# Transformer block with two attention branches and a mixture of experts

A Trainium2 kernel in Tile, and a series of changes to it. Each change is traced through the code, then its result is given.

The kernel normalises the input and meta tokens, transposes them into high and low fp32r parts (`uH`, `uL`), and projects them with weights that `take` hands out in the order in which `setup` queued them. Branch A builds stick-breaking weights in `a_weights`, branch B builds softmax weights over latent keys under a top-k mask, and `attend` turns either into a value product by transposing the weights on TensorE and accumulating in one PSUM bank. The branches are projected up, gated, summed and projected out, and followed by routed experts whose rows are gathered and scattered through DRAM. Most large SBUF tiles come from a few shared tags, with 27 `R`, 8 `W`, 4 `P`, 4 `A` and 6 `H` slots. Tracked dependences and slot releases order the engines; the printed code sets no semaphore.

## The inputs

The reference program's inputs, by name, type and shape:

~~~text
x: float32 [1, 512, 1024]
meta_tokens: float32 [16, 1024]
norm_mix_g: float32 [1, 1024]
w_in: float32 [1, 1024, 4824]
w_uk: float32 [1, 8, 128, 48]
w_uv: float32 [1, 8, 128, 64]
w_up_a: float32 [1, 512, 1024]
w_up_b: float32 [1, 512, 1024]
w_o: float32 [1, 1024, 1024]
norm_ffn_g: float32 [1, 1024]
w_group: float32 [1, 1024, 4]
b_group: float32 [1, 4]
w_router: float32 [1, 1024, 32]
b_router: float32 [1, 32]
w1: float32 [1, 32, 1024, 512]
w3: float32 [1, 32, 1024, 512]
w2: float32 [1, 32, 512, 1024]
norm_final_g: float32 [1024]
~~~

## The kernel

This version passes the check below. Parts that the changes do not touch are left out, as marked.

~~~python
from contextlib import ExitStack
import numpy as np
import concourse.bass as bass
import concourse.tile as tile
from concourse import mybir
from concourse._compat import with_exitstack
F32 = mybir.dt.float32
F32R = mybir.dt.float32r
F16 = mybir.dt.float16
BF16 = mybir.dt.bfloat16
I32 = mybir.dt.int32
U32 = mybir.dt.uint32
AF = mybir.ActivationFunctionType
ALU = mybir.AluOpType
AX = mybir.AxisListType
D = 1024
T = 512
NM = 16
NK = T + NM
NB = 4
NHEAD = 8
HD = 64
NE = 32
DE = 512
EPS = 1e-6
NEG = -1e30
SLOT = 4224
CAP = 64
MAX_OV = 16
O_QA, O_KA, O_VA, O_QB, O_CKV, O_QI, O_KI, O_GA, O_GB = 0, 512, 1024, 1536, 2048, 2192, 2704, 2776, 3800
# ... lines 31 to 57 left out
def halves(n):
    return [(0, n)] if n <= 512 else [(0, n // 2), (n // 2, n)]
class Body:
    def __init__(self, ctx, tc, aps):
# ... lines 62 to 64 left out
        self.cp = ent(tc.tile_pool(name="cp", bufs=1))
        self.big = ent(tc.tile_pool(name="big", bufs=1))
        self.sm = ent(tc.tile_pool(name="sm", bufs=2))
        self.ps = ent(tc.tile_pool(name="ps", bufs=1, space=bass.MemoryType.PSUM))
        self.dr = ent(tc.tile_pool(name="dr", bufs=1, space=bass.MemoryType.DRAM))
# ... lines 70 to 74 left out
    def nm(self, s):
        self.n += 1
        return f"{s}{self.n}"
    def R(self, shape, dt=F32, s="r"):
        return self.big.tile(shape, dt, name=self.nm(s), tag="R", bufs=self.NR)
    def W(self, shape, dt=F32R, s="w"):
        return self.big.tile(shape, dt, name=self.nm(s), tag="W", bufs=self.NW)
    def P(self, shape, dt=F32, s="p"):
        return self.big.tile(shape, dt, name=self.nm(s), tag="P", bufs=self.NP)
    def A(self, shape, dt=F32, s="a"):
        return self.big.tile(shape, dt, name=self.nm(s), tag="A", bufs=self.NA)
    def H(self, shape, dt=F32, s="h"):
        return self.big.tile(shape, dt, name=self.nm(s), tag="H", bufs=self.NH)
    NR, NW, NP, NA, NH = 27, 8, 4, 4, 6
    def mm(self):
        return self.ps.tile([128, 512], F32, name=self.nm("mm"), tag="mm", bufs=5)
    def tr(self):
        return self.ps.tile([128, 512], F32, name=self.nm("tr"), tag="tr", bufs=2)
    def av(self):
        return self.ps.tile([128, 512], F32, name=self.nm("av"), tag="av", bufs=1)
    def S(self, shape, dt=F32, s="s", bufs=2, tag=None):
        return self.sm.tile(shape, dt, name=self.nm(s), tag=tag or s, bufs=bufs)
    def C(self, shape, dt=F32, s="c"):
        return self.cp.tile(shape, dt, name=self.nm(s), tag=self.nm(s), bufs=1)
    def queue(self, shape, *pieces):
        self.loads.append((shape, pieces))
    def run_ahead(self, n=None):
        want = min(len(self.loads), self.taken + (self.ahead if n is None else n))
        while len(self.issued) < want:
            shape, pieces = self.loads[len(self.issued)]
            t = self.R(shape, F32, "raw")
            for dst, src in pieces:
                self.nc.sync.dma_start(dst(t), src)
            self.issued.append(t)
    def take(self):
        self.run_ahead(max(self.ahead, 1))
        t = self.issued[self.taken]
        self.issued[self.taken] = None
        self.taken += 1
        self.run_ahead()
        return t
    def split(self, raw, n=None, eng=None):
        shape = [128] + list(raw.shape[1:])
        hi, lo = self.W(shape), self.W(shape)
        r, h, l = raw, hi, lo
        if n is not None:
            r, h, l = raw[:, :, :n], hi[:, :, :n], lo[:, :, :n]
        self.nc.scalar.activation(h, r, AF.Copy)
        (eng or self.nc.vector).tensor_tensor(l, r, h.bitcast(F32), ALU.subtract)
        return hi, lo
    def pair_split(self, hi, lo, src, scale=None):
        if scale is None:
            self.nc.scalar.activation(hi, src, AF.Copy)
            self.nc.vector.tensor_tensor(lo, src, hi.bitcast(F32), ALU.subtract)
        else:
            self.nc.scalar.activation(hi, src, AF.Copy, scale=scale)
            self.nc.vector.scalar_tensor_tensor(lo, src, scale, hi.bitcast(F32), op0=ALU.mult, op1=ALU.subtract)
    def setup(self):
        nc, a = self.nc, self.a
        cs = self.C([128, C_N], F32, "const")
        nc.scalar.dma_start(cs, a["consts"])
        self.cs = cs
        self.idt = cs[:, C_ID:C_ID + 128]
        self.idb = self.C([128, 128], BF16, "idb")
        nc.vector.tensor_copy(self.idb, self.idt)
        self.maskb = self.C([128, 128], BF16, "maskb")
        nc.vector.tensor_copy(self.maskb, cs[:, C_MASK:C_MASK + 128])
        self.srope = self.C([128, 128], F32R, "srope")
        nc.vector.tensor_copy(self.srope, cs[:, C_ROPE:C_ROPE + 128])
        self.nhalf = self.C([128, 1], F32, "nhalf")
        nc.gpsimd.memset(self.nhalf, -0.5)
        self.gat = [self.dr.tile([128, 8, 512], F32, name=f"gate{i}", tag=f"gate{i}") for i in range(2)]
        self.u2d = self.dr.tile([T, D], F32, name="u2d", tag="u2d")
        self.y2d = self.dr.tile([2 * T, D], F32, name="y2d", tag="y2d")
        win = a["w_in"].rearrange("(c p) n -> p c n", p=128)
        def unit(*cols):
            for kh in range(2):
                pc, at = [], 0
                for c0, n in cols:
                    pc.append((lambda t, at=at, n=n: t[:, :, at:at + n],
                               win[:, 4 * kh:4 * kh + 4, c0:c0 + n]))
                    at += n
                self.queue([128, 4, 256], *pc)
        def unit128(c0):
            self.queue([128, 8, 128], (lambda t: t, win[:, :, c0:c0 + 128]))
        unit((O_CKV, 144), (O_KI, 72))
        unit((O_QI, 256))
        unit((O_QI + 256, 256))
        unit((O_VA, 256))
        unit((O_VA + 256, 256))
        self.gate_n = 0
        for g in range(4):
            if g == 0:
                unit128(O_QA)
                unit128(O_KA)
            if g < 3:
                unit128(O_QA + 128 * (g + 1))
                unit128(O_KA + 128 * (g + 1))
            else:
                unit((O_QB, 256))
                unit((O_QB + 256, 256))
            for i in range(4 * g, 4 * g + 4):
                unit128((O_GA if i < 8 else O_GB) + 128 * (i % 8))
        for w in ("w_up_a", "w_up_b"):
            v = a[w].rearrange("(c p) n -> p c n", p=128)
            for nh in range(2):
                for kp in range(2):
                    self.queue([128, 2, 512], (lambda t: t, v[:, 2 * kp:2 * kp + 2, 512 * nh:512 * nh + 512]))
        v = a["w_o"].rearrange("(c p) n -> p c n", p=128)
        for nh in range(2):
            for kp in range(4):
                self.queue([128, 2, 512], (lambda t: t, v[:, 2 * kp:2 * kp + 2, 512 * nh:512 * nh + 512]))
        self.expert_at = len(self.loads)
        pcs = [self.expert_pieces(a["w1"][e], a["w3"][e], a["w2"][e]) for e in range(NE)]
        for e in range(NE + 1):
            seq = pcs[e][:4] if e < NE else []
            seq = seq + (pcs[e - 1][8:] if e > 0 else []) + (pcs[e][4:8] if e < NE else [])
            for shape, src in seq:
                self.queue(shape, (lambda t: t, src))
    def expert_pieces(self, w1, w3, w2):
        r = []
        for w in (w1, w3):
            v = w.rearrange("(p c) f -> p c f", p=128)
            for g in range(4):
                r.append(([128, 2, 512], v[:, 2 * g:2 * g + 2, :]))
        v = w2.rearrange("(p c) f -> p c f", p=128)
        for g in range(4):
            r.append(([128, 1, 1024], v[:, g:g + 1, :]))
        return r
    def rstd(self, x, rows=128):
        nc = self.nc
        junk = self.A([128, D], F32, "junk")
        ss = self.S([128, 1], F32, "ss")
        nc.scalar.activation(junk[:rows], x, AF.Square, accum_out=ss[:rows])
        ms = self.S([128, 1], F32, "ms")
        nc.vector.tensor_scalar(ms[:rows], ss[:rows], 1.0 / D, EPS, op0=ALU.mult, op1=ALU.add)
        rs = self.S([128, 1], F32, "rs")
        nc.gpsimd.tensor_tensor(rs[:rows], ms[:rows], self.nhalf[:rows], ALU.pow)
        return rs
    def stage_u(self):
        nc, a = self.nc, self.a
        self.uH = [self.R([128, 2, NK], F32R, "uH") for _ in range(4)]
        self.uL = [self.R([128, 2, NK], F32R, "uL") for _ in range(4)]
        xs = []
        xm = self.P([128, D], F32, "xm")
        nc.scalar.dma_start(xm[:NM], a["meta_tokens"])
        for b in range(NB):
            t = self.R([128, D], F32, "x")
            nc.sync.dma_start(t, a["x"][128 * b:128 * b + 128])
            xs.append(t)
            if b == 0:
                gb = self.P([128, D], F32, "gmix")
                nc.scalar.dma_start(gb, a["norm_mix_g"].partition_broadcast(128))
            self.run_ahead(1 if b == 1 else 0)
        for b in range(NB + 1):
            x, rows = (xs[b], 128) if b < NB else (xm, NM)
            rs = self.rstd(x[:rows], rows)
            xn = x
            nc.vector.scalar_tensor_tensor(xn[:rows], x[:rows], rs[:rows, 0:1], gb[:rows], op0=ALU.mult, op1=ALU.mult)
            if b < NB:
                for q in range(2):
                    p = self.tr()
                    for i in range(4):
                        nc.tensor.transpose(p[:, 128 * i:128 * i + 128], xn[:, 512 * q + 128 * i:512 * q + 128 * i + 128], self.idt)
                    for i in range(2):
                        c0 = NM + 128 * b
                        self.pair_split(self.uH[2 * q + i][:, :, c0:c0 + 128], self.uL[2 * q + i][:, :, c0:c0 + 128],
                                        p[:, 256 * i:256 * i + 256].rearrange("p (c n) -> p c n", c=2))
            else:
                p = self.tr()
                for i in range(8):
                    nc.tensor.transpose(p[:, 16 * i:16 * i + 16], xn[:NM, 128 * i:128 * i + 128], self.idt[:NM, :NM])
                for i in range(4):
                    self.pair_split(self.uH[i][:, :, 0:NM], self.uL[i][:, :, 0:NM],
                                    p[:, 32 * i:32 * i + 32].rearrange("p (c n) -> p c n", c=2))
        self.umH = self.R([128, 8, 128], F32R, "umH")
        self.umL = self.R([128, 8, 128], F32R, "umL")
        for um, u in ((self.umH, self.uH), (self.umL, self.uL)):
            nc.vector.memset(um.bitcast(F32), 0.0)
            for i in range(4):
                nc.vector.tensor_copy(um[:, 2 * i:2 * i + 2].rearrange("p c (r m) -> p c r m", r=4)[:, :, :, 0:NM],
                                      u[i][:, :, 0:NM].bitcast(F32).unsqueeze(2).to_broadcast([128, 2, 4, NM]))
    def ust(self, c, b):
        if b < NB:
            cols = slice(NM + 128 * b, NM + 128 * b + 128)
            return self.uH[c // 2][:, c % 2, cols], self.uL[c // 2][:, c % 2, cols]
        return self.umH[:, c, :], self.umL[:, c, :]
    def proj_nat(self, blocks, n, evac):
        nc = self.nc
        w = [self.split(self.take(), n if n < 256 else None) for _ in range(2)]
        for i, b in enumerate(blocks):
            if i % 2 == 0:
                pt = self.mm()
            o = pt[:, 256 * (i % 2):256 * (i % 2) + n]
            for c in range(8):
                hi, lo = w[c // 4]
                sh, sl = self.ust(c, b)
                for k, (s, m) in enumerate(((sh, hi), (sh, lo), (sl, hi))):
                    nc.tensor.matmul(o, s, m[:, c % 4, :n], start=(c == 0 and k == 0), stop=(c == 7 and k == 2))
            evac(b, o)
    def proj_t(self, evac, keys=False, eng=None):
        nc = self.nc
        hi, lo = self.split(self.take(), eng=eng)
        for x0, x1 in [(0, 264), (264, 528)] if keys else [(NM, NK)]:
            p = self.mm()
            for c in range(8):
                uh, ul = self.uH[c // 2][:, c % 2, x0:x1], self.uL[c // 2][:, c % 2, x0:x1]
                for k, (s, m) in enumerate(((hi, uh), (hi, ul), (lo, uh))):
                    nc.tensor.matmul(p[:, :x1 - x0], s[:, c, :], m, start=(c == 0 and k == 0), stop=(c == 7 and k == 2))
            evac(x0, x1, p[:, :x1 - x0])
    def rope(self, o1, o2, x1, x2, cos, sin, shape):
# ... lines 286 to 291 left out
        v = [i[:, :n].rearrange(f"p ({' '.join(names)}) -> p {' '.join(names)}", **kw) for i in t]
        nc.gpsimd.tensor_tensor(v[0], x1, cos, ALU.mult)
        nc.gpsimd.tensor_tensor(v[1], x2, sin, ALU.mult)
        nc.gpsimd.tensor_tensor(v[2], x2, cos, ALU.mult)
        nc.gpsimd.tensor_tensor(v[3], x1, sin, ALU.mult)
        nc.vector.tensor_tensor(o1, v[0], v[1], ALU.subtract)
        nc.vector.tensor_tensor(o2, v[2], v[3], ALU.add)
    def cossin(self, b0, nb):
        r = []
        for c in (C_COS, C_SIN):
            r.append(self.cs[:, c + 8 * b0:c + 8 * (b0 + nb)].rearrange("p (b f) -> p b f", b=nb))
        return r
    def stage_c(self):
        nc = self.nc
        cn = self.P([128, 4, 216], F32, "cn")
        cm = self.H([128, 1, 216], F32, "cm")
        self.wi = self.C([128, 4, 8], F32, "wi")
        def evac(b, p):
            nc.scalar.activation(cn[:, b, :] if b < NB else cm[:, 0, :], p, AF.Copy)
        self.proj_nat(list(range(5)), 216, evac)
        nc.vector.tensor_copy(self.wi, cn[:, :, 208:216])
        xt = self.P([128, 4, 2, 128], F32, "xt")
        xtm = self.H([128, 1, 2, 128], F32, "xtm")
        for c, x, b0, nb in ((cn, xt, 0, 4), (cm, xtm, 4, 1)):
            nc.gpsimd.memset(x[:, :, 0, :], 0.0)
            cos, sin = self.cossin(b0, nb)
            kr, ki = c[:, :, 128:144], c[:, :, 144:208]
            k2 = x[:, :, 0, 0:64].rearrange("p b (r f) -> p b r f", r=2)
            i2 = x[:, :, 1, :].rearrange("p b (r f) -> p b r f", r=2)
            for src, dst in ((kr, k2), (ki, i2)):
                y = self.S([128, 4, 16], F32, "ropey")
                self.rope(y[:, :nb, 0:8], y[:, :nb, 8:16], src[:, :, 0:8], src[:, :, 8:16], cos, sin, [128, nb, 8])
                nc.vector.tensor_copy(dst[:, :, :, 0:16], y[:, :nb].unsqueeze(2).to_broadcast([128, nb, 2, 16]))
            for bb in range(nb):
                nc.vector.tensor_copy(i2[:, bb, :, 16:64], ki[:, bb, 16:64].unsqueeze(1).to_broadcast([128, 2, 48]))
        self.kr = self.R([128, NK], F32R, "kr")
        self.kiHL = self.R([128, 2, NK], F32R, "kiHL")
        self.ckv = self.R([128, 2, NK], F32R, "ckv")
        self.ckm = self.C([128, 2, 128], F32R, "ckm")
        for j in range(3):
            p, pm = self.tr(), self.tr()
            src = [xt[:, b, j, :] if j < 2 else cn[:, b, 0:128] for b in range(4)]
            sm_ = xtm[:, 0, j, :] if j < 2 else cm[:, 0, 0:128]
            for b in range(4):
                nc.tensor.transpose(p[:, 128 * b:128 * b + 128], src[b], self.idt)
            nc.tensor.transpose(pm[:, 0:128], sm_, self.idt)
            for q, c0, n in ((p, NM, T), (pm, 0, NM)):
                if j == 0:
                    nc.scalar.activation(self.kr[:, c0:c0 + n], q[:, :n], AF.Copy)
                    nc.vector.tensor_tensor(self.kr[32:64, c0:c0 + n], q[32:64, :n], self.kr[32:64, c0:c0 + n].bitcast(F32), ALU.subtract)
                else:
                    t = self.kiHL if j == 1 else self.ckv
                    self.pair_split(t[:, 0, c0:c0 + n], t[:, 1, c0:c0 + n], q[:, :n])
            if j == 2:
                self.pair_split(self.ckm[:, 0, :], self.ckm[:, 1, :], pm[:, 0:128])
    def nat_q(self):
        nc = self.nc
        t = [self.P([128, 2, 512], F32, "nat") for _ in range(2)]
        for u in range(2):
            self.proj_nat(list(range(4)), 256, lambda b, p: nc.scalar.activation(
                t[b // 2][:, b % 2, 256 * u:256 * u + 256], p, AF.Copy))
        for i in range(2):
            for bb in range(2):
                x = t[i][:, bb].rearrange("p (h f) -> p h f", h=8)
                cos, sin = self.cossin(2 * i + bb, 1)
                self.rope(x[:, :, 0:8], x[:, :, 8:16], x[:, :, 0:8], x[:, :, 8:16],
                          cos.to_broadcast([128, 8, 8]), sin.to_broadcast([128, 8, 8]), [128, 8, 8])
        return t
    def q_pair_from_nat(self, t, g, scale):
        p = self.tr()
        for b in range(4):
            self.nc.tensor.transpose(p[:, 128 * b:128 * b + 128], t[b // 2][:, b % 2, 128 * g:128 * g + 128], self.idt)
        return self.q_pair(p, scale)
    def q_pair(self, p, scale):
        q = self.P([128, 2, 512], F32R, "Q")
        self.pair_split(q[0:64, 0], q[64:128, 0], p[0:64], scale) if False else None
        nc = self.nc
        for i, (s, d) in enumerate(((slice(0, 64), slice(64, 128)), (slice(64, 128), slice(0, 64)))):
            nc.scalar.activation(q[s, i], p[s], AF.Copy, scale=scale)
            nc.vector.scalar_tensor_tensor(q[d, i], p[s], scale, q[s, i].bitcast(F32), op0=ALU.mult, op1=ALU.subtract)
        return q
    def logits(self, q, i, j, hl, diag=False):
        nc = self.nc
        r = []
        nk = NM + 128 * (j + 1)
        for x0, x1 in halves(nk):
            p = self.mm()
            st = q[:, i, 128 * j:128 * j + 128]
            d = diag and x1 == nk
            nc.tensor.matmul(p[:, :x1 - x0], st, hl[:, 0, x0:x1], start=True, stop=False)
            nc.tensor.matmul(p[:, :x1 - x0], st, hl[:, 1, x0:x1], start=False, stop=not d)
            if d:
                nc.tensor.matmul(p[:, x1 - x0 - 128:x1 - x0], self.idb, self.maskb, start=False, stop=True)
            r.append((x0, x1, p[:, :x1 - x0]))
        return r
    OFF = [0, 144, 416, 816]
    def stage_scores(self):
        nc = self.nc
        self.sc = self.C([128, 1344], F32, "score")
        nat = self.nat_q()
        for g in range(4):
            q = self.q_pair_from_nat(nat, g, 1.0)
            for i in range(2):
                h = 2 * g + i
                for j in range(4):
                    for x0, x1, p in self.logits(q, i, j, self.kiHL):
                        r = self.H([128, 400], F32, "relu")
                        nc.scalar.activation(r[:, :x1 - x0], p, AF.Relu)
                        o = self.sc[:, self.OFF[j] + x0:self.OFF[j] + x1]
                        w = self.wi[:, j, h:h + 1]
                        if h == 0:
                            nc.vector.tensor_scalar(o, r[:, :x1 - x0], w, 0.0, op0=ALU.mult, op1=ALU.add)
                        else:
                            nc.vector.scalar_tensor_tensor(o, r[:, :x1 - x0], w, o, op0=ALU.mult, op1=ALU.add)
        for j in range(4):
            o = self.OFF[j] + NM + 128 * j + 64
            nc.gpsimd.memset(self.sc[0:64, o:o + 64], -3.0e38)
    def stage_topk(self, j):
        nc = self.nc
        nk = self.WID[j]
        w = self.sc[:, self.OFF[j]:self.OFF[j] + nk]
        if j == 0:
            nc.vector.tensor_scalar(w, w, -1.0, None, op0=ALU.mult)
            back = w[:, ::-1]
            for r in range((nk - 128) // 8):
                m8 = self.S([128, 8], F32, "m8")
                nc.vector.max(m8, back)
                nc.vector.match_replace(back, m8, back, -3.4e38)
            nc.vector.tensor_scalar(w, w, -3.2e38, NEG, op0=ALU.is_lt, op1=ALU.mult)
        else:
            for r in range(16):
                m8 = self.S([128, 8], F32, "m8")
                nc.vector.max(m8, w)
                nc.vector.match_replace(w, m8, w, -3.4e38)
            nc.vector.tensor_scalar(w, w, -3.2e38, NEG, op0=ALU.is_gt, op1=ALU.mult)
        nc.gpsimd.memset(w[0:64, nk - 64:nk], NEG)
    def v_tiles(self):
        v = [self.R([128, 8, 128], F32R, "V") for _ in range(4)]
        vm = self.R([128, 8, 128], F32R, "VM")
        self.nc.gpsimd.memset(vm.bitcast(F32), 0.0)
        return v, vm
    def v_put(self, v, vm, b, p, h0, nh):
        src = p.rearrange("p (h f) -> p h f", h=nh)
        if b < NB:
            self.pair_split(v[b][:, h0:h0 + nh, 0:64], v[b][:, h0:h0 + nh, 64:128], src)
        else:
            for par in range(2):
                rows = slice(64 * par, 64 * par + 64)
                t = vm[rows, h0:h0 + nh, :].rearrange("p (g r) f -> p g r f", r=2)[:, :, par, :]
                s = src[rows].rearrange("p (g r) f -> p g r f", r=2)[:, :, par, :]
                self.pair_split(t[:, :, 0:64], t[:, :, 64:128], s)
    def attend(self, a, v, vm, g, ym, yout):
        nc = self.nc
        am = self.H([128, 4, 128], F32, "am")
        nc.gpsimd.memset(am, 0.0)
        for j in range(4):
            nc.gpsimd.tensor_copy(am[:, j].rearrange("p (i r m) -> p i r m", i=2, r=2)[:, :, :, 0:NM],
                                  a[j][:, :, 0:NM].unsqueeze(2).to_broadcast([128, 2, 2, NM]))
        pm = self.tr()
        for j in range(4):
            nc.tensor.transpose(pm[:, 128 * j:128 * j + 128], am[:, j], self.idt)
        mt = self.H([128, 512], F32R, "mt")
        nc.scalar.activation(mt, pm, AF.Copy)
        for r in (32, 96):
            nc.vector.tensor_tensor(mt[r:r + 32], pm[r:r + 32], mt[r:r + 32].bitcast(F32), ALU.subtract)
        yf = self.H([128, 512], F32, "yf")
        for i in range(2):
            h = 2 * g + i
            o = self.av()
            nc.tensor.matmul(o, vm[:, h, :], mt, start=True, stop=False)
            for kt in range(4):
                n = 128 * (4 - kt)
                p = self.tr()
                for j in range(kt, 4):
                    nc.tensor.transpose(p[:, 128 * (j - kt):128 * (j - kt) + 128],
                                        a[j][:, i, NM + 128 * kt:NM + 128 * kt + 128], self.idt)
                t = self.A([128, 2, 512], F32R, "aT")
                self.pair_split(t[:, 0, :n], t[:, 1, :n], p[:, :n])
                for s in range(2):
                    nc.tensor.matmul(o[:, 128 * kt:], v[kt][:, h, :], t[:, s, :n],
                                     start=False, stop=(kt == 3 and s == 1))
            top, bot = (slice(0, 64), slice(64, 128)) if i == 0 else (slice(64, 128), slice(0, 64))
            tmp = self.H([128, 512], F32, "yt")
            nc.scalar.activation(tmp[top], o[bot], AF.Copy)
            nc.vector.tensor_tensor(yf[top], o[top], tmp[top], ALU.add)
        y = self.R([128, 2, 512], F32R, ym)
        self.pair_split(y[:, 0], y[:, 1], yf)
        yout.append(y)
    def gate_unit(self):
        u = self.gate_n
        self.gate_n += 1
        nc = self.nc
        def evac(x0, x1, p):
            s = self.H([128, 512], F32, "gst")
            nc.scalar.activation(s, p, AF.Copy)
            nc.scalar.dma_start(self.gat[u // 8][:, u % 8, :], s)
        self.proj_t(evac, eng=nc.gpsimd)
    def a_values(self):
        v, vm = self.v_tiles()
        for u in range(2):
            self.proj_nat(list(range(5)), 256, lambda b, p: self.v_put(v, vm, b, p, 4 * u, 4))
        self.va = v, vm
        self.ya = []
    def a_qk(self):
        nc = self.nc
        qs = []
        self.proj_t(lambda x0, x1, p: qs.append(self.q_pair(p, 0.125)))
        hl = [self.R([128, 2, NK], F32R, "HL") for _ in range(2)]
        def evk(x0, x1, p):
            for i in range(2):
                s = slice(64 * i, 64 * i + 64)
                for d in (s, slice(64 - 64 * i, 128 - 64 * i)):
                    nc.scalar.activation(hl[i][d, 0, x0:x1], p[s], AF.Copy)
                for d in (s, slice(64 - 64 * i, 128 - 64 * i)):
                    nc.vector.tensor_tensor(hl[i][d, 1, x0:x1], p[s], hl[i][s, 0, x0:x1].bitcast(F32), ALU.subtract)
        self.proj_t(evk, keys=True)
        return qs[0], hl
    WID = [NM + 128 * (j + 1) for j in range(4)]
    PLACE = {3: (0, 0), 2: (1, 0), 1: (2, 0), 0: (2, 544)}
    LEN = [1056, 800, 832]
    def view(self, t, j):
        k, o = self.PLACE[j]
        return t[k][:, o:o + 2 * self.WID[j]].rearrange("p (i n) -> p i n", i=2)
    def a_weights(self, q, hl):
        nc = self.nc
        tl = [self.R([128, 1056], F32, "Z") for _ in range(3)]
        te = [self.R([128, 1056], F32, "E") for _ in range(3)]
        n = self.LEN
        for j in (3, 2, 1, 0):
            for i in range(2):
                for x0, x1, p in self.logits(q, i, j, hl[i], diag=True):
                    nc.scalar.activation(self.view(tl, j)[:, i, x0:x1], p, AF.Copy)
            k = self.PLACE[j][0]
            if j != 1:
                nc.gpsimd.tensor_scalar(te[k][:, :n[k]], tl[k][:, :n[k]], 40.0, None, op0=ALU.min)
        for k in range(3):
            nc.scalar.activation(te[k][:, :n[k]], te[k][:, :n[k]], AF.Exp)
        for k in range(3):
            nc.scalar.activation(te[k][:, :n[k]], te[k][:, :n[k]], AF.Ln, bias=1.0)
        for j in (3, 2, 1, 0):
            k = self.PLACE[j][0]
            if j != 0:
                z, e = tl[k][:, :n[k]], te[k][:, :n[k]]
                nc.vector.tensor_tensor(e, z, e, ALU.max)
            for i in range(2):
                e = self.view(te, j)[:, i, ::-1]
                nc.vector.tensor_tensor_scan(e, e, e, 0.0, ALU.add, ALU.max)
            if j != 1:
                z, e = tl[k][:, :n[k]], te[k][:, :n[k]]
                nc.gpsimd.tensor_tensor(z, z, e, ALU.subtract)
                nc.scalar.activation(z, z, AF.Exp)
        return [self.view(tl, j) for j in range(4)]
    def b_values(self):
        nc, a = self.nc, self.a
        uv = self.A([128, 8, 64], F32, "uv")
        nc.scalar.dma_start(uv, a["w_uv"].rearrange("h c d -> c h d"))
        uvr = self.R([128, 2, 512], F32R, "uvr")
        self.pair_split(uvr[:, 0], uvr[:, 1], uv.rearrange("p h d -> p (h d)"))
        v, vm = self.v_tiles()
        for b in range(5):
            p = self.mm()
            if b < 4:
                s = [self.ckv[:, k, NM + 128 * b:NM + 128 * b + 128] for k in range(2)]
            else:
                s = [self.ckm[:, k, :] for k in range(2)]
            for k, (x, y) in enumerate(((0, 0), (0, 1), (1, 0))):
                nc.tensor.matmul(p, s[x], uvr[:, y], start=(k == 0), stop=(k == 2))
            self.v_put(v, vm, b, p, 0, 8)
        self.vb = v, vm
        self.yb = []
    def b_keys(self):
        nc, a = self.nc, self.a
        uk = self.A([128, 8, 128], F32, "uk")
        nc.gpsimd.memset(uk, 0.0)
        for r in range(2):
            nc.scalar.dma_start(uk[:, :, 64 * r + 16:64 * r + 64], a["w_uk"].rearrange("h c n -> c h n"))
        self.uk = self.R([128, 8, 128], F32R, "ukH"), self.R([128, 8, 128], F32R, "ukL")
        self.pair_split(self.uk[0], self.uk[1], uk)
    def b_weights(self, nat, g):
        nc = self.nc
        ukH, ukL = self.uk
        q = self.q_pair_from_nat(nat, g, 0.125)
        hls = []
        for i in range(2):
            h = 2 * g + i
            hl = self.R([128, 2, NK], F32R, "HL")
            for x0, x1 in halves(NK):
                p = self.mm()[:, :x1 - x0]
                nc.tensor.matmul(p, ukH[:, h], self.ckv[:, 0, x0:x1], start=True, stop=False)
                nc.tensor.matmul(p, ukH[:, h], self.ckv[:, 1, x0:x1], start=False, stop=False)
                nc.tensor.matmul(p, ukL[:, h], self.ckv[:, 0, x0:x1], start=False, stop=False)
                nc.tensor.matmul(p, self.srope, self.kr[:, x0:x1], start=False, stop=True)
                self.pair_split(hl[:, 0, x0:x1], hl[:, 1, x0:x1], p)
            hls.append(hl)
        tl = [self.R([128, 1056], F32, "L") for _ in range(3)]
        for i in range(2):
            mx = self.S([128, 8], F32, "mx")
            for j in (3, 2, 1, 0):
                for k, (x0, x1, p) in enumerate(self.logits(q, i, j, hls[i])):
                    bias = self.sc[:, self.OFF[j] + x0:self.OFF[j] + x1]
                    c = j if k == 0 else 4
                    nc.vector.tensor_tensor_reduce(self.view(tl, j)[:, i, x0:x1], p, bias, 1.0, -3.0e38, ALU.add, ALU.max, mx[:, c:c + 1])
            nc.vector.tensor_tensor(mx[:, 3:4], mx[:, 3:4], mx[:, 4:5], ALU.max)
            nm = self.S([128, 4], F32, "nmx")
            nc.vector.tensor_scalar(nm, mx[:, 0:4], -1.0, None, op0=ALU.mult)
            sm_ = self.S([128, 4], F32, "smx")
            for j in (3, 2, 1, 0):
                w = self.view(tl, j)[:, i]
                nc.scalar.activation(w, w, AF.Exp, bias=nm[:, j:j + 1], accum_out=sm_[:, j:j + 1])
            rc = self.S([128, 4], F32, "rcx")
            nc.vector.reciprocal(rc, sm_)
            for j in (3, 2, 1, 0):
                w = self.view(tl, j)[:, i]
                nc.vector.tensor_scalar(w, w, rc[:, j:j + 1], None, op0=ALU.mult)
        return [self.view(tl, j) for j in range(4)]
    def gate_load(self, br):
        gt = []
        for q in range(4):
            t = self.R([128, 2, 512], F32, "gate")
            self.nc.scalar.dma_start(t, self.gat[br][:, 2 * q:2 * q + 2, :])
            gt.append(t)
        for t in gt:
            self.nc.scalar.activation(t, t, AF.Sigmoid)
        return gt
    def up_half(self, br, nh):
        nc = self.nc
        if br == 1 and nh == 0:
            self.zH, self.zL = [], []
        y = self.yb if br else self.ya
        w = [self.split(self.take()) for _ in range(2)]
        for d in range(4):
            dd = 4 * nh + d
            p = self.mm()
            for c in range(4):
                hi, lo = w[c // 2]
                wh, wl = hi[:, c % 2, 128 * d:128 * d + 128], lo[:, c % 2, 128 * d:128 * d + 128]
                for k, (s, m) in enumerate(((wh, 0), (wh, 1), (wl, 0))):
                    nc.tensor.matmul(p, s, y[c][:, m, :], start=(c == 0 and k == 0), stop=(c == 3 and k == 2))
            g = self.gt[br][dd // 2][:, dd % 2, :]
            nc.vector.tensor_tensor(g, p, g, ALU.mult)
            if br == 1:
                o = self.gt[0][dd // 2][:, dd % 2, :]
                nc.gpsimd.tensor_tensor(o, o, g, ALU.add)
                if dd % 2 == 0:
                    self.zH.append(self.R([128, 2, 512], F32R, "zH"))
                    self.zL.append(self.R([128, 2, 512], F32R, "zL"))
                self.pair_split(self.zH[dd // 2][:, dd % 2, :], self.zL[dd // 2][:, dd % 2, :], o)
# ... lines 639 to 762 left out
        def look(tbl, out):
            t = self.H([128, 8, 32], F32, "look")
            nc.vector.tensor_tensor(t, self.eh.rearrange("p b k e -> p (b k) e"), tbl.unsqueeze(1).to_broadcast([128, 8, 32]), ALU.mult)
            nc.vector.tensor_reduce(out, t, axis=AX.X, op=ALU.add)
# ... lines 767 to 817 left out
    def gather(self, x, rows, idx):
        self.nc.gpsimd.indirect_dma_start(
            out=x[:rows], out_offset=None, in_=self.u2d[:, :],
            in_offset=bass.IndirectOffsetOnAxis(ap=idx, axis=0), bounds_check=T - 1, oob_is_err=False)
    def scatter(self, y, idx):
        self.nc.gpsimd.indirect_dma_start(
            out=self.y2d[:, :], out_offset=bass.IndirectOffsetOnAxis(ap=idx, axis=0),
            in_=y, in_offset=None, bounds_check=2 * T - 1, oob_is_err=False)
# ... lines 826 to 839 left out
    def up(self, xs, par, get):
        nc = self.nc
        p = self.mm()
        for g in range(4):
            hi, lo = self.split(get())
            for c in range(2):
                st = xs[(2 * g + c) // 4][:, (2 * g + c) % 4, par].rearrange("p s n -> p (s n)")
                nc.tensor.matmul(p, st, hi[:, c, :], start=(g == 0 and c == 0), stop=False)
                nc.tensor.matmul(p, st, lo[:, c, :], start=False, stop=(g == 3 and c == 1))
        tmp = self.H([64, 512], F32, "etmp")
        nc.scalar.activation(tmp, p[64:128], AF.Copy)
        nc.vector.tensor_tensor(tmp, p[0:64], tmp, ALU.add)
        return tmp
    def hidden(self, g1, g3):
        nc = self.nc
        nc.scalar.activation(g1, g1, AF.Silu)
        hid = self.H([64, 4, 128], F32, "hid")
        nc.vector.tensor_tensor(hid.rearrange("t c p -> t p c"), g1.rearrange("t (p c) -> t p c", c=4),
                                g3.rearrange("t (p c) -> t p c", c=4), ALU.mult)
        return hid
    def down(self, hid, get, ytile, yrows):
        nc = self.nc
        p = self.tr()
        for c in range(4):
            nc.tensor.transpose(p[:, 64 * c:64 * c + 64], hid[:, c, :], self.idt[:64, :64])
        ht = self.S([128, 4, 64], F32, "ht", bufs=2)
        nc.vector.tensor_copy(ht.rearrange("p c n -> p (c n)"), p[:, 0:256])
        o = [self.mm() for _ in range(2)]
        for c in range(4):
            w2 = get()
            for n in range(2):
                nc.tensor.matmul(o[n][0:64], ht[:, c, :], w2[:, 0, 512 * n:512 * n + 512], start=(c == 0), stop=(c == 3))
        nc.scalar.activation(ytile[yrows, 0:512], o[0][0:64], AF.Copy)
        nc.vector.tensor_copy(ytile[yrows, 512:1024], o[1][0:64])
    def stage_moe(self):
        nc = self.nc
        X = [self.P([128, D], F32, "X") for _ in range(2)]
        for x in X:
            nc.gpsimd.memset(x, 0.0)
        xs, ys, hid = {}, {}, {}
        for e in range(NE + 1):
            pr, par = divmod(e, 2)
            if e == 0:
                self.gather(X[0], 128, self.tok[:, 0:1])
            if e < NE and par == 0:
                xs[pr] = self.x_pair(X[pr % 2])
                ys[pr] = self.P([128, D], F32, "Y")
# ... lines 887 to 899 left out
        a = self.a
        with self.tc.For_i(0, n, 1) as i:
            e = nc.sync.value_load(self.ove[0:1, bass.ds(i, 1)], min_val=0, max_val=NE - 1)
            ti = self.S([128, 2], I32, "ovi", bufs=1)
# ... lines 904 to 910 left out
            def get():
                shape, src = next(pieces)
                t = self.R(shape, F32, "raw")
                nc.sync.dma_start(t, src)
                return t
            y = self.P([128, D], F32, "Y")
            nc.gpsimd.memset(y[64:128], 0.0)
            g1 = self.up(xs, 0, get)
            self.down(self.hidden(g1, self.up(xs, 0, get)), get, y, slice(0, 64))
            self.scatter(y, ti[:, 1:2])
    def stage_out(self):
        nc, a = self.nc, self.a
        gf = self.A([128, D], F32, "gfin")
        nc.scalar.dma_start(gf, a["norm_final_g"].partition_broadcast(128))
        yv = self.y2d.rearrange("(t k) d -> t k d", k=2)
        for b in range(NB):
            h = self.h[b]
            for k in range(2):
                y = self.R([128, D], F32, "yin")
                nc.sync.dma_start(y, yv[128 * b:128 * b + 128, k, :])
                nc.vector.scalar_tensor_tensor(h, y, self.gates[:, b, k:k + 1], h, op0=ALU.mult, op1=ALU.add)
            rs = self.rstd(h)
            o = self.A([128, D], F32, "out")
            nc.vector.scalar_tensor_tensor(o, h, rs[:, 0:1], gf, op0=ALU.mult, op1=ALU.mult)
            nc.sync.dma_start(a["out"][128 * b:128 * b + 128, :], o)
@with_exitstack
def block_kernel(ctx: ExitStack, tc: tile.TileContext, **aps):
    s = Body(ctx, tc, aps)
    s.setup()
    s.stage_u()
    s.stage_c()
    s.stage_scores()
    s.a_values()
    aw = s.a_weights(*s.a_qk())
    for g in range(4):
        if g < 3:
            nxt = s.a_weights(*s.a_qk())
        else:
            nat = s.nat_q()
            s.b_keys()
            nxt = s.b_weights(nat, 0)
        s.attend(aw, *s.va, g, "ya", s.ya)
        for j in ((3,), (2,), (1, 0), ())[g]:
            s.stage_topk(j)
        for _ in range(4):
            s.gate_unit()
        aw = nxt
    s.b_values()
    s.gt = [s.gate_load(0)]
    for g in range(4):
        if g < 3:
            nxt = s.b_weights(nat, g + 1)
        s.attend(aw, *s.vb, g, "yb", s.yb)
        if g in (1, 2):
            s.up_half(0, g - 1)
        aw = nxt
    s.gt.append(s.gate_load(1))
    s.up_half(1, 0)
    s.up_half(1, 1)
    s.ahead = 14
    s.stage_o()
    s.slots()
    s.ahead = 20
    s.stage_moe()
    s.stage_out()
_INS = ["x", "meta_tokens", "norm_mix_g", "w_in", "w_uk", "w_uv", "w_up_a", "w_up_b", "w_o", "norm_ffn_g",
        "w_group", "b_group", "w_router", "b_router", "w1", "w3", "w2", "norm_final_g"]
_LAYERED = ("norm_mix_g", "w_in", "w_uk", "w_uv", "w_up_a", "w_up_b", "w_o", "norm_ffn_g",
            "w_group", "b_group", "w_router", "b_router", "w1", "w3", "w2", "x")
def kernel(**inputs):
    import numpy as _np
    import concourse.bacc as _bacc
    from concourse.bass_utils import run_bass_kernel_spmd as _run
    nc = _bacc.Bacc("TRN2", target_bir_lowering=False, num_devices=1)
    arrays, aps = {}, {}
    for name in _INS:
        a = _np.ascontiguousarray(inputs[name])
        arrays[f"in_{name}"] = a
        ap = nc.dram_tensor(f"in_{name}", a.shape, mybir.dt.from_np(a.dtype), kind="ExternalInput").ap()
        aps[name] = ap[0] if name in _LAYERED else ap
    c = constants()
    arrays["in_consts"] = c
    aps["consts"] = nc.dram_tensor("in_consts", c.shape, F32, kind="ExternalInput").ap()
    out = nc.dram_tensor("out", (1, T, D), F32, kind="ExternalOutput").ap()
    aps["out"] = out[0]
    with tile.TileContext(nc) as tc:
        block_kernel(tc, **aps)
    r = _run(nc, [arrays], core_ids=[0])
    return r.results[0]["out"]
~~~

## The check

Each version is built for the chip and then run in the instruction-level simulator with its race detector on. The run must end, and the outputs must be finite and agree with the reference within bounds. A version can fail by a data race (a PSUM bank conflict among them), a semaphore race, a deadlock, NaN or inf, wrong values, a read of memory that it has not written, or a refusal by the build. The simulator fills memory that was never written with NaN and refuses most reads of bytes that still belong to an earlier tile. Tile gives a tile its slot at its first write; tiles of one tag take their slots in the order in which the code first writes them, while other ready work may be reordered; a deadlock over slots is found when the kernel is built.

## Change 1, to the kernel above

~~~diff
--- before.py
+++ after.py
@@ -160,13 +160,12 @@
         unit((O_CKV, 144), (O_KI, 72))
         unit((O_QI, 256))
         unit((O_QI + 256, 256))
+        unit128(O_QA)
+        unit128(O_KA)
         unit((O_VA, 256))
         unit((O_VA + 256, 256))
         self.gate_n = 0
         for g in range(4):
-            if g == 0:
-                unit128(O_QA)
-                unit128(O_KA)
             if g < 3:
                 unit128(O_QA + 128 * (g + 1))
                 unit128(O_KA + 128 * (g + 1))
@@ -447,18 +446,11 @@
         for j in range(4):
             nc.gpsimd.tensor_copy(am[:, j].rearrange("p (i r m) -> p i r m", i=2, r=2)[:, :, :, 0:NM],
                                   a[j][:, :, 0:NM].unsqueeze(2).to_broadcast([128, 2, 2, NM]))
-        pm = self.tr()
-        for j in range(4):
-            nc.tensor.transpose(pm[:, 128 * j:128 * j + 128], am[:, j], self.idt)
         mt = self.H([128, 512], F32R, "mt")
-        nc.scalar.activation(mt, pm, AF.Copy)
-        for r in (32, 96):
-            nc.vector.tensor_tensor(mt[r:r + 32], pm[r:r + 32], mt[r:r + 32].bitcast(F32), ALU.subtract)
         yf = self.H([128, 512], F32, "yf")
         for i in range(2):
             h = 2 * g + i
             o = self.av()
-            nc.tensor.matmul(o, vm[:, h, :], mt, start=True, stop=False)
             for kt in range(4):
                 n = 128 * (4 - kt)
                 p = self.tr()
@@ -469,7 +461,15 @@
                 self.pair_split(t[:, 0, :n], t[:, 1, :n], p[:, :n])
                 for s in range(2):
                     nc.tensor.matmul(o[:, 128 * kt:], v[kt][:, h, :], t[:, s, :n],
-                                     start=False, stop=(kt == 3 and s == 1))
+                                     start=(kt == 0 and s == 0), stop=False)
+            if i == 0:
+                pm = self.tr()
+                for j in range(4):
+                    nc.tensor.transpose(pm[:, 128 * j:128 * j + 128], am[:, j], self.idt)
+                nc.scalar.activation(mt, pm, AF.Copy)
+                for r in (32, 96):
+                    nc.vector.tensor_tensor(mt[r:r + 32], pm[r:r + 32], mt[r:r + 32].bitcast(F32), ALU.subtract)
+            nc.tensor.matmul(o, vm[:, h, :], mt, start=False, stop=True)
             top, bot = (slice(0, 64), slice(64, 128)) if i == 0 else (slice(64, 128), slice(0, 64))
             tmp = self.H([128, 512], F32, "yt")
             nc.scalar.activation(tmp[top], o[bot], AF.Copy)
@@ -538,7 +538,7 @@
                 nc.vector.tensor_tensor_scan(e, e, e, 0.0, ALU.add, ALU.max)
             if j != 1:
                 z, e = tl[k][:, :n[k]], te[k][:, :n[k]]
-                nc.gpsimd.tensor_tensor(z, z, e, ALU.subtract)
+                (nc.gpsimd if k == 1 else nc.vector).tensor_tensor(z, z, e, ALU.subtract)
                 nc.scalar.activation(z, z, AF.Exp)
         return [self.view(tl, j) for j in range(4)]
     def b_values(self):
@@ -940,8 +940,9 @@
     s.stage_u()
     s.stage_c()
     s.stage_scores()
+    hp = tc.high_priority
+    aw = s.a_weights(*s.a_qk())
     s.a_values()
-    aw = s.a_weights(*s.a_qk())
     for g in range(4):
         if g < 3:
             nxt = s.a_weights(*s.a_qk())
@@ -949,18 +950,21 @@
             nat = s.nat_q()
             s.b_keys()
             nxt = s.b_weights(nat, 0)
-        s.attend(aw, *s.va, g, "ya", s.ya)
+        with hp(offset=400):
+            s.attend(aw, *s.va, g, "ya", s.ya)
+        for _ in range(4):
+            s.gate_unit()
         for j in ((3,), (2,), (1, 0), ())[g]:
             s.stage_topk(j)
-        for _ in range(4):
-            s.gate_unit()
         aw = nxt
     s.b_values()
-    s.gt = [s.gate_load(0)]
     for g in range(4):
         if g < 3:
             nxt = s.b_weights(nat, g + 1)
-        s.attend(aw, *s.vb, g, "yb", s.yb)
+        with hp(offset=200):
+            s.attend(aw, *s.vb, g, "yb", s.yb)
+        if g == 0:
+            s.gt = [s.gate_load(0)]
         if g in (1, 2):
             s.up_half(0, g - 1)
         aw = nxt
~~~

The change runs `a_weights` before `a_values` with the weight queue reordered to match, closes each `attend` group with the `mt` matmul, raises `attend`'s priority, and moves `gate_unit`, `gate_load(0)` and some subtractions. Two things are to be checked: whether the `kt == 0` matmul opens the group over every column of `o`, and whether the `R` slots suffice for the new order of first writes.

With `n = 128 * (4 - kt)`, the operand `t[:, s, :n]` is 512 columns wide at `kt == 0`, `o[:, 128 * kt:]` is all of `o`, and `v[0][:, h, :]` yields 128 partitions. The Trainium skill's page "PSUM — Partial Sum Buffer" states that a group's first matmul clears the written bits of the whole 2 KiB bank on the quadrants it writes, then overwrites. `start=(kt == 0 and s == 0)` therefore opens every element; seven matmuls and the `mt` one accumulate. `mt` is written under `if i == 0:`, ahead of both matmuls that read it.

The queue now runs two raws for `stage_c`, four for `nat_q`, `O_QA`, `O_KA`, four for `O_VA`: the order of the calls. At the first `a_weights`, `R` holds eight `uH`/`uL`, `umH`, `umL`, `kr`, `ckv`, two `HL`, three `Z`, three `E`: 20 of 27. The printed kernel held five `V`/`VM` there instead of two `um`, 23, beside the same prefetch.

`a_values` then needs 12 + 3 + 5 = 20, and the loop starts from the old 18. `gate_load(0)` only claims its four tiles later, before `up_half` first reads them.

Verdict: it passes the check.

Result: the version passed the check.

## Change 2, to the kernel above

~~~diff
--- before.py
+++ after.py
@@ -160,13 +160,12 @@
         unit((O_CKV, 144), (O_KI, 72))
         unit((O_QI, 256))
         unit((O_QI + 256, 256))
+        unit128(O_QA)
+        unit128(O_KA)
         unit((O_VA, 256))
         unit((O_VA + 256, 256))
         self.gate_n = 0
         for g in range(4):
-            if g == 0:
-                unit128(O_QA)
-                unit128(O_KA)
             if g < 3:
                 unit128(O_QA + 128 * (g + 1))
                 unit128(O_KA + 128 * (g + 1))
@@ -940,8 +939,9 @@
     s.stage_u()
     s.stage_c()
     s.stage_scores()
+    hp = tc.high_priority
+    aw = s.a_weights(*s.a_qk())
     s.a_values()
-    aw = s.a_weights(*s.a_qk())
     for g in range(4):
         if g < 3:
             nxt = s.a_weights(*s.a_qk())
@@ -949,18 +949,21 @@
             nat = s.nat_q()
             s.b_keys()
             nxt = s.b_weights(nat, 0)
-        s.attend(aw, *s.va, g, "ya", s.ya)
+        with hp(offset=400):
+            s.attend(aw, *s.va, g, "ya", s.ya)
+        for _ in range(4):
+            s.gate_unit()
         for j in ((3,), (2,), (1, 0), ())[g]:
             s.stage_topk(j)
-        for _ in range(4):
-            s.gate_unit()
         aw = nxt
     s.b_values()
-    s.gt = [s.gate_load(0)]
     for g in range(4):
         if g < 3:
             nxt = s.b_weights(nat, g + 1)
-        s.attend(aw, *s.vb, g, "yb", s.yb)
+        with hp(offset=200):
+            s.attend(aw, *s.vb, g, "yb", s.yb)
+        if g == 0:
+            s.gt = [s.gate_load(0)]
         if g in (1, 2):
             s.up_half(0, g - 1)
         aw = nxt
~~~

The change runs the first `a_weights` before `a_values` with its two weight units queued earlier, raises the priority of `attend`, puts `gate_unit` before `stage_topk`, and moves `gate_load(0)` after the first `yb` attend. Two things are to be checked: whether each `take` receives the unit its caller expects, and whether the 27 `R` slots suffice with `umH` and `umL` live across `a_weights`.

`unit` queues two raws and `unit128` one. The queue is now two for `O_CKV`/`O_KI`, four for `O_QI`, one `O_QA`, one `O_KA`, four `O_VA`. The calls take two in `stage_c`, four in `nat_q`, one for `q_pair` and one for `evk` in `a_qk`, four in `a_values`. In the loop each `g` takes its two `unit128` raws, or four `O_QB` raws at `g == 3`, then four gates. `attend`, `stage_topk` and `gate_load` take none, so moving them shifts nothing.

At the first `a_weights`, `kiHL` and the `x` tiles have had their last readers. `R` holds eight `uH`/`uL`, `umH`, `umL`, `kr`, `ckv`: 12. Two `HL`, three `Z` and three `E` make 20 of 27. The printed kernel had five `V`/`VM` in place of the two `um`, 23, with the same prefetch.

`a_values` adds five to 12 plus three `Z`, again 20, then drops `um`, so the loop starts from the old 18. Priority leaves first writes within a tag in code order. `gate_load(0)` claims its four tiles after the first `yb`, and `up_half(0, 0)` reads the first two of them at `g == 1`.

Verdict: it passes the check.

Result: the version passed the check.

## Change 3, to the kernel above

~~~diff
--- before.py
+++ after.py
@@ -219,7 +219,7 @@
         xm = self.P([128, D], F32, "xm")
         nc.scalar.dma_start(xm[:NM], a["meta_tokens"])
         for b in range(NB):
-            t = self.R([128, D], F32, "x")
+            t = self.A([128, D], F32, "x")
             nc.sync.dma_start(t, a["x"][128 * b:128 * b + 128])
             xs.append(t)
             if b == 0:
@@ -469,7 +469,15 @@
                 self.pair_split(t[:, 0, :n], t[:, 1, :n], p[:, :n])
                 for s in range(2):
                     nc.tensor.matmul(o[:, 128 * kt:], v[kt][:, h, :], t[:, s, :n],
-                                     start=False, stop=(kt == 3 and s == 1))
+                                     start=(kt == 0 and s == 0), stop=False)
+            if i == 0:
+                pm = self.tr()
+                for j in range(4):
+                    nc.tensor.transpose(pm[:, 128 * j:128 * j + 128], am[:, j], self.idt)
+                nc.scalar.activation(mt, pm, AF.Copy)
+                for r in (32, 96):
+                    nc.vector.tensor_tensor(mt[r:r + 32], pm[r:r + 32], mt[r:r + 32].bitcast(F32), ALU.subtract)
+            nc.tensor.matmul(o, vm[:, h, :], mt, start=False, stop=True)
             top, bot = (slice(0, 64), slice(64, 128)) if i == 0 else (slice(64, 128), slice(0, 64))
             tmp = self.H([128, 512], F32, "yt")
             nc.scalar.activation(tmp[top], o[bot], AF.Copy)
~~~

The change moves the `x` tiles of `stage_u` to tag `A`, and in `attend` sets `start` at `kt == 0`, recomputes `mt` and adds a closing `mt` matmul, keeping the earlier ones. Two things are to be checked: whether `o` ends with the meta-token product counted exactly once, and whether `junk` in `rstd` can get an `A` slot while the `x` tiles await normalisation.

In `attend` the early `nc.tensor.matmul(o, vm[:, h, :], mt, start=True, stop=False)` stays, with `mt` written before it. At `kt == 0`, `s == 0` the new `start` covers `o[:, 0:]`, all 512 columns and 128 partitions, so on the chip the early product is overwritten. The rewrite of `mt` under `if i == 0:` repeats the same values from `am`, and the closing matmul with `start=False` adds them. On the chip the meta-token product is counted once.

In `stage_u` the four loads `nc.sync.dma_start(t, a["x"][128 * b:128 * b + 128])` now first-write four `A` tiles, and `NA` is 4. `rstd` for block 0 then asks for `junk = self.A([128, D], F32, "junk")`, first written by the `AF.Square` activation: a fifth tile with zero slots free.

An `x` slot is released after its block's transposes. They wait for the in-place scaling by `rs`, which waits for `ms`, which waits for `ss`, the `accum_out` of that same activation. The other three blocks each need their own `junk`, behind the first in the tag's order. All four holders wait on `junk` and `junk` waits on them: a deadlock at build.

Verdict: it deadlocks.

Result: the version deadlocked.

~~~text
DeadlockException: Deadlock detected!
Tile junk26_106 (needed by I-108, InstActivation from kernel.py::208) is waiting for a slot of tag 'A' of pool 'big' (bufs=4); all of that tag's slots are held by x20_93, x22_97, x24_102, x25_104.
If the tiles on a line above must be live at the same time, raise bufs= for their tag or give some of them another tag.
  line 1004, in kernel: with tile.TileContext(nc) as tc:
~~~
